# A change to a kernel

A Trainium2 kernel in raw Bass. Each change is traced through the code before it is run; then its result is given, and at the end why.

## The inputs

From the reference program:

~~~python
D_MODEL = 1024
BATCH = 1
SEQ = 512
DEPTH = 1
CHUNK = 64
SGU_BLOCK = 128
D_A = 1024
A_GROUPS = 8
A_GROUP_DIM = D_A // A_GROUPS
D_B = 1024
POOL_WINDOWS = (2, 4, 8, 16)
B_GROUPS = len(POOL_WINDOWS)
B_GROUP_DIM = D_B // B_GROUPS
D_C = 1024
CONV_WIDTH = 3
N_BRANCH = 3
SPLIT_SIZES = (D_A, D_A, D_A, D_B, D_B, D_C, D_C, D_C, D_C, N_BRANCH * D_MODEL)
N_IN = sum(SPLIT_SIZES)
SPLIT_OFFSETS = tuple(int(o) for o in np.cumsum(SPLIT_SIZES)[:-1])
RMS_EPS = 1e-6
LN_EPS = 1e-5
DEPTH_2 = 2
N_EVEN = (DEPTH_2 + 1) // 2
N_ODD = DEPTH_2 // 2
EPS = 1e-6
W_A = 1024
S5_GROUP = 16
S5_GROUPS = W_A // S5_GROUP
S5_STATE = 64
S5_DT_MIN = 1e-3
S5_DT_MAX = 1e-1
W_B = 1024
CONV_K = 31
EV_INNER = W_A + W_B
EV_IN = 2 * W_A + 3 * W_B
GLA_HEADS = 4
GLA_DV = 2048
GLA_DK = GLA_DV // 2
GLA_HK = GLA_DK // GLA_HEADS
GLA_HV = GLA_DV // GLA_HEADS
GLA_LOWRANK = 16
GLA_TAU = 16.0
GLA_CHUNK = 64
OD_IN = 2 * GLA_DK + 2 * GLA_DV + GLA_LOWRANK
_drawn_inputs = setup_inputs
def setup_inputs(seed=0):
    out = dict(first_inputs(seed))
    for name, value in second_inputs(seed + 1).items():
        if name != "x":
            out[name + "_2"] = value
    return out
def setup_inputs(seed=0):
    import zlib
    import numpy as np
    out = dict(_drawn_inputs(seed))
    spreads = {}
    factors = {'sgu_ln_g': 4.017,
     'sgu_ln_b': 8.0,
     'sgu_b': 3.22,
     'pool_b': 8.0,
     'conv_b': 8.0,
     's5_lambda_re_2': 200.0,
     's5_b_glu_2': 8.0,
     'conv_ln_b_2': 3.204,
     's5_lambda_im_2': 28.376,
     's5_log_dt_2': 30.528,
     's5_b_re_2': 38.88,
     's5_b_im_2': 39.656,
     's5_c_re_2': 39.024,
     's5_c_im_2': 38.84}
    for name, (base, spread) in spreads.items():
        noise = np.random.default_rng([zlib.crc32(name.encode()), seed]).standard_normal(out[name].shape)
        drawn = base * np.exp(spread * noise) if base else spread * noise
        out[name] = __import__('jax').numpy.asarray(drawn.astype(out[name].dtype))
    for name, factor in factors.items():
        out[name] = (out[name] * factor).astype(out[name].dtype)
    return out
~~~

## The kernel

This version passes the check below. Parts that the changes do not touch are left out, as marked.

~~~python
from contextlib import ExitStack
import numpy as np
import concourse.bass as bass
from concourse import mybir
F32 = mybir.dt.float32
F32R = mybir.dt.float32r
U32 = mybir.dt.uint32
ALU = mybir.AluOpType
ACT = mybir.ActivationFunctionType
P = 128
SEQ = 512
D = 1024
KT = D // P
TT = SEQ // P
NC = 512
RING = 4
SGU_GROUPS = 8
CHUNK = 64
POOL_WINDOWS = (2, 4, 8, 16)
PPAD = 16
CONV_K = 31
CPAD = CONV_K - 1
RMS_EPS = 1e-6
LN_EPS = 1e-5
S5_GROUP = 16
S5_STATE = 64
SEG, SEG_CH = 8, 16
T4 = 4
NCH = SEQ // T4
FB = 8
PAIRS = D // (2 * S5_GROUP)
PP = PAIRS - 8
HEADS = 4
HK = 256
HV = 512
LOWRANK = 16
GLA_TAU = 16.0
GCH = SEQ // CHUNK
TWO_PI = 2.0 * np.pi
PI_A = 6.28125
PI_B = float(np.float32(np.floor((TWO_PI - PI_A) * 2 ** 21) / 2 ** 21))
PI_C = float(np.float32(TWO_PI - PI_A - PI_B))
ROUND = 12582912.0
VEC = {n: i for i, n in enumerate(
    ["norm_g", "pool_b", "pool_scale", "conv_w0", "conv_w1", "conv_w2", "conv_b", "norm_pre0", "norm_pre1",
     "b_glu", "conv_b_2", "ln_g2", "ln_b2", "b_pw", "gla_norm_g"])}
VEC_CONV = 16
N_VEC = VEC_CONV + CONV_K
JOBS = []
def _add(name, chunks=0, side=0, a=0, d=0, lo=None):
    JOBS.append((name, chunks, side, a, d, lo))
def _section(name, a=0, d=0, chunks=4):
    for u in range(2):
        _add(f"{name}.{u}", chunks, 0, a, d)
# ... lines 55 to 110 left out
NAMES = [j[0] for j in JOBS]
def _sum(column, upto):
    return sum(j[column] for j in JOBS[:upto])
def chunks_before(name):
    return _sum(1, NAMES.index(name))
def used_after(name):
    return _sum(1, NAMES.index(name) + 1)
def side_after(name, k=0):
    i = NAMES.index(name)
    return _sum(2, i) + (k if k else JOBS[i][2])
def act_after(name, k=0):
    i = NAMES.index(name)
    return _sum(3, i) + (k if k else JOBS[i][3])
def dve_after(name, k=0):
    i = NAMES.index(name)
    return _sum(4, i) + (k if k else JOBS[i][4])
UNITS = [j[0] for j in JOBS if j[1]]
N_STATIC = _sum(1, len(JOBS))
HEAD_CHUNKS = 16
V_AT, R_AT, QK_AT = 0, 4, 8
HST = 5
HSEQ_ACT, HSEQ_DVE = 6, 12
def out_at(last):
    return QK_AT if last else QK_AT + 4
def head_base(h):
    return h * HEAD_CHUNKS + (N_STATIC + 4)
def loaded(h, at, last=False):
    before = 16 * (N_STATIC // RING) + 32
    return h * 80 + before + {V_AT: 16, R_AT: 32, QK_AT: 48 if last else 64, QK_AT + 4: 80}[at]
W_IN = {n: i * D for i, n in enumerate(
    ["a_u", "a_v", "a_z", "b_p", "b_z", "c_h", "c_b", "c_c", "c_z", "g0", "g1", "g2"])}
EV_IN = {n: i * D for i, n in enumerate(["a_in", "a_z2", "b_val", "b_gate", "b_z2"])}
class Order:
    def __init__(self, eng, sem):
        self.eng, self.sem, self.n, self.base = eng, sem, 0, 0
    def inc(self, instruction):
        instruction.then_inc(self.sem, 1)
        self.n += 1
        return self.n
    def wait(self, n=None):
        self.eng.wait_ge(self.sem, self.base + (self.n if n is None else n))
def three_branch_s5_gla_kernel(nc, a, out):
    ctx = ExitStack()
    with ctx:
        def sem(name):
            return ctx.enter_context(nc.semaphore(name))
        at = {}
        start = nc.sbuf_base + -nc.sbuf_base % 32
        def region(name, size):
            at[name] = region.top
            region.top += size
# ... lines 162 to 167 left out
        ctx.enter_context(nc.sbuf_tensor("arena", [P, (region.top - nc.sbuf_base + 3) // 4], F32))
        def put(name, where, shape, dt=F32, skip=0):
            return nc.alloc_sbuf_tensor_at(name, [P, *shape], dt, offset=at[where] + skip, align_bytes=4)
        WR = put("WR", "WR", [RING, 2, NC])
        WH = put("WH", "WH", [RING, 2, NC], F32R)
        WL = put("WL", "WL", [RING, 2, NC], F32R)
        HH = put("HH", "HH", [KT, SEQ], F32R)
        HL = put("HL", "HL", [KT, SEQ], F32R)
        YH = put("YH", "YH", [KT, SEQ], F32R)
        YL = put("YL", "YL", [KT, SEQ], F32R)
        ident = put("ident", "ident", [P])
        PRM = put("PRM", "PRM", [8 * N_VEC])
        TMP = put("TMP", "TMP", [2, NC])
        XN0 = put("XN0", "R1", [TT, D])
        V = put("V", "R1", [TT, D])
        CH = put("CH", "R1", [KT, PPAD + SEQ])
        U = put("U", "R2", [KT, SEQ])
        X = put("X", "R3", [TT, D])
        WIN = put("WIN", "R3", [3, PPAD + SEQ])
        M = put("M", "R4", [KT, SEQ])
        XN1 = put("XN1", "R4", [TT, D])
        G = put("G", "R5", [KT, SEQ])
        LNROWS = put("LNROWS", "R5", [2, D])
        SGW = put("SGW", "R5", [SGU_GROUPS, P], skip=8192)
        SGWT = put("SGWT", "R6", [SGU_GROUPS, P])
        SGB = put("SGB", "R6", [SGU_GROUPS, P], skip=4096)
        PW = put("PW", "R6", [4, 2, 256])
        FROW = put("FROW", "R6", [D])
        PR = put("PR", "R6", [3, P])
        GRE = put("GRE", "YH", [PAIRS, 5, S5_GROUP])
        GNI = put("GNI", "YH", [PAIRS, 5, S5_GROUP], skip=10240)
        TM = put("TM", "YH", [PAIRS, 64], skip=20480)
        CRAW = put("CRAW", "YH", [2, 4, P], skip=28672)
        KS = put("KS", "YH", [PAIRS // 2, T4, S5_GROUP], skip=28672)
        WST = put("WST", "R4", [2, PAIRS, T4, S5_GROUP])
        BRAW = put("BRAW", "R5", [2, PAIRS, S5_GROUP], skip=12288)
        WTS = put("WTS", "R3", [2, PAIRS, 64])
        PT = put("PT", "R3", [2, PAIRS, S5_GROUP])
        DT2 = put("DT2", "R3", [PAIRS, 64], skip=4096)
        LS = put("LS", "R6", [20, PAIRS], skip=1536)
        LAM = put("LAM", "LAM", [3, PAIRS])
        DCOL = put("DCOL", "SMALL", [PAIRS])
        INVC = put("INVC", "SMALL", [PPAD], skip=128)
        MJ = put("MJ", "SMALL", [4], skip=192)
# ... lines 212 to 214 left out
        STAT = put("STAT", "SMALL", [4, 4], skip=272)
        BNA = put("BNA", "SMALL", [4, 2], skip=336)
        EPS = put("EPS", "SMALL", [2], skip=368)
        BNS = put("BNS", "R6", [TT, 2, 6])
        CP = put("CP", "R1", [KT, CPAD + SEQ])
        UT = put("UT", "R2", [PAIRS, NCH])
        YA = put("YA", "R2", [KT, SEQ])
        WT = [put("WT_re", "R3", [PAIRS, P]), put("WT_im", "R5", [PAIRS, P])]
        VT = [put("VT_0", "R3", [2, PAIRS // 2, P]), put("VT_1", "HL", [2, PAIRS // 2, P])]
        T6 = [put("T6_0", "R5", [PAIRS // 2, P], skip=8192), put("T6_1", "R6", [PAIRS // 2, P])]
        X1 = put("X1", "R3", [TT, D])
        AS = put("AS", "R4", [2, 32, T4, S5_GROUP])
        AZ = put("AZ", "R4", [KT, SEQ])
        BZ = put("BZ", "R5", [KT, SEQ])
        XN2 = put("XN2", "R5", [TT, D])
        MU = put("MU", "R6", [SEQ])
        RS = put("RS", "R6", [SEQ])
        ONES = put("ONES", "R6", [P], skip=2048)
        GLUV = put("GLUV", "R6", [2, NC], skip=4096)
        GATEV = put("GATEV", "R4", [2, NC])
        SQ = put("SQ", "R3", [KT, SEQ])
        TAB = put("TAB", "R6", [2, PAIRS, SEG_CH])
        LAM64 = put("LAM64", "R6", [3, PAIRS], skip=4096)
        Q0 = put("Q0", "R6", [2, PAIRS, SEG_CH // 2], skip=4608)
        SEG1 = put("SEG1", "R5", [2, PAIRS, SEG])
        SEG2 = put("SEG2", "R5", [2, PAIRS, SEG], skip=2048)
        SEGV = put("SEGV", "R5", [2, 2, PAIRS - PP, SEG], skip=4096)
        FIX = put("FIX", "R5", [2, FB, SEG - 1, SEG_CH - 1])
        PROW0 = put("PROW0", "YL", [D])
        S = put("S", "YH", [2, PAIRS, NCH])
        YT = put("YT", "HH", [T4, D])
        YO = put("YO", "R2", [TT, D])
        YO2 = put("YO2", "R2", [TT, D])
        QK = put("QK", "R1", [4, SEQ])
        BC = put("BC", "R1", [2, SEQ], skip=8192)
        ET = put("ET", "R1", [2, SEQ], skip=12288)
        LWR = put("LWR", "R4", [KT, LOWRANK], skip=8192)
        LWH = put("LWH", "R4", [KT, P], F32R)
        LWL = put("LWL", "R4", [KT, P], F32R, skip=4096)
        QD = put("QD", "R4", [2, SEQ])
        KE = put("KE", "R4", [2, SEQ], skip=4096)
        KD1 = put("KD1", "R4", [2, TT, CHUNK], skip=8192)
        KTK = put("KTK", "R4", [TT, 2, P], skip=12288)
        PROW1 = put("PROW1", "R4", [D])
        V2 = put("V2", "R5", [TT, HV])
        RR = put("RR", "R5", [4, SEQ], skip=8192)
        ATS = put("ATS", "R6", [TT, P])
        CMASK = put("CMASK", "R6", [P], skip=2048)
        SMASK = put("SMASK", "R6", [2 * SEQ], skip=2560)
        GU = put("GU", "R6", [HK], skip=6656)
        LR = put("LR", "TMP", [SEQ])
        DEC = put("DEC", "TMP", [2, GCH], skip=2048)
        DD = put("DD", "TMP", [2, TT], skip=2112)
        OH = put("OH", "YH", [4, SEQ], F32R)
        OL = put("OL", "YH", [4, SEQ], F32R, skip=8192)
        ST = put("ST", "YL", [2, 2, HV])
        ON = put("ON", "YL", [TT, HV], skip=8192)
        KX = put("KX", "YL", [2, SEQ], skip=8192)
        QX = put("QX", "YL", [2, SEQ], skip=12288)
        PS = ctx.enter_context(nc.psum_tensor("PS", [P, 8, NC], F32))
        def bank(name, m):
            return PS[:, 4 * (NAMES.index(name) % 2) + m, :]
        d_wt = nc.dram_tensor("d_wt", [P, 2, PAIRS, P], F32, kind="Internal").ap()
        d_g = nc.dram_tensor("d_g", [P, 2, PAIRS, P], F32, kind="Internal").ap()
        d_tm = nc.dram_tensor("d_tm", [P, PAIRS, P], F32, kind="Internal").ap()
        d_x1 = nc.dram_tensor("d_x1", [SEQ, D], F32, kind="Internal").ap()
# ... lines 281 to 299 left out
        pool_rep = sem("pool_rep")
        sgw_masked = sem("sgw_masked")
        tmp_free = sem("tmp_free")
        ya_ready, d_ready, yb_ready, pads = sem("ya_ready"), sem("d_ready"), sem("yb_ready"), sem("pads")
        cpads = sem("cpads")
        x1_done, xn1, sq1, std1, sq2, std2 = (sem(n) for n in (
            "x1_done", "xn1", "sq1", "std1", "sq2", "std2"))
        states, conv_done = sem("states"), sem("conv_done")
        dve_states = sem("dve_states")
        carried, states_fixed = sem("carried"), sem("states_fixed")
        ya_final, z_cent, z_sq, z_norm, z_act, ones_in = (sem(n) for n in (
            "ya_final", "z_cent", "z_sq", "z_norm", "z_act", "ones_in"))
        sq3, std3, x2_done, sq4, std4, xn2 = (sem(n) for n in ("sq3", "std3", "x2_done", "sq4", "std4", "xn2"))
        lw_in, lw_zero, lw_hi, lw_lo, gla_consts = (sem(n) for n in (
            "lw_in", "lw_zero", "lw_hi", "lw_lo", "gla_consts"))
        gu_in = sem("gu_in")
        e_abs, g_scan, e_q, e_ke, e_d, dec_in, qd_done, kx_done, qx_done = (sem(n) for n in (
            "e_abs", "g_scan", "e_q", "e_ke", "e_d", "dec_in", "qd_done", "kx_done", "qx_done"))
        lr_out, g_out, kt_out, sc_out, d_out, o_out, ot_out = (sem(n) for n in (
# ... lines 319 to 327 left out
        def col(name, kt, n=1):
            c = 8 * VEC[name] + kt
            return PRM[:, c:c + n]
        def tokens(dram):
            return dram.rearrange("(t p) d -> p t d", p=P)
        def correction(b, ri, q, slot):
            seg = S[:, :, FB * b:FB * b + FB, :].rearrange("p r g (s j) -> p r g s j", j=SEG_CH)
            shape = [P, FB, SEG - 1, SEG_CH - 1]
            return (FIX[:, slot], seg[:, ri, :, 1:SEG, 0:SEG_CH - 1],
                    TAB[:, q, FB * b:FB * b + FB, 0:SEG_CH - 1].unsqueeze(2).to_broadcast(shape),
                    seg[:, ri ^ q, :, 0:SEG - 1, SEG_CH - 1:SEG_CH].to_broadcast(shape),
                    ALU.subtract if (ri, q) == (0, 1) else ALU.add)
        x_d = tokens(a["x"][0])
        ctx.enter_context(nc.allow_non_contiguous_dma(reason="small S5 tables, loaded once"))
        block = ctx.enter_context(nc.Block())
        @block.sync
        def _(sp):
# ... lines 345 to 350 left out
            for name, n in rows:
                src = a[name][0] if name == "conv_w" else a[name]
                sp.dma_start(PR[r0:r0 + 8 * n, 0, :], src.rearrange("k (r p) -> (k r) p", p=P)).then_inc(prm_in, 16)
                r0 += 8 * n
# ... lines 355 to 358 left out
            def halves_out(dst, src, which):
                for g in range(2):
                    half = slice(64 * g, 64 * g + 64)
                    sp.dma_start(dst[half, :, half], src(half)).then_inc(which, 16)
            def chunk(n, src, first=False):
                slot = n % RING
                if n >= RING:
                    sp.wait_ge(w_lo, n - RING + 1)
                sp.dma_start(WR[:, slot, :, :], src.rearrange("(k p) n -> p k n", p=P)).then_inc(w_loaded[slot], 16)
            def c_tables():
                for i, name in enumerate(("s5_c_re_2", "s5_c_im_2")):
                    src = a[name][0].rearrange("(t r g) p n -> r g p t n", r=8, g=2)
                    for r in range(8):
                        for g in range(2):
                            sp.dma_start(CRAW[16 * r:16 * r + 16, i, :, 64 * g:64 * g + 64], src[r, g]).then_inc(c_in, 16)
            def unit(name, src, col0):
                for q in range(4):
                    chunk(chunks_before(name) + q, src[q * 2 * P:(q + 1) * 2 * P, col0:col0 + NC])
            def section(name, src, col0, rows=D):
                n0 = chunks_before(name + ".0")
                per = rows // (2 * P)
                if n0 < RING:
                    for u in range(2):
                        if u:
                            c_tables()
                        for q in range(per):
                            chunk(n0 + u * per + q, src[q * 2 * P:(q + 1) * 2 * P, col0 + u * NC:col0 + (u + 1) * NC])
                    return
                with sp.Fori(0, 2) as u:
                    for q in range(per):
                        slot = q % RING
                        sp.wait_ge(w_lo, u * per + (n0 + q - RING + 1))
                        sp.dma_start(WR[:, slot, :, :],
                                     src[q * 2 * P:(q + 1) * 2 * P, bass.ds(u * NC + col0, NC)]
                                     .rearrange("(k p) n -> p k n", p=P)).then_inc(w_loaded[slot], 16)
# ... lines 394 to 408 left out
            sp.wait_ge(banks_dve, dve_after("w_t.3"))
            for ri in range(2):
                halves_out(d_wt[:, ri], lambda h: WTS[h, ri, :, :], s5_out)
            section("b_p", w_in, W_IN["b_p"])
            sp.wait_ge(lagged, 2)
# ... lines 414 to 438 left out
            sp.wait_ge(m_acc, 16)
            for ri in range(2):
                sp.dma_start(WT[ri][:, :, :].rearrange("p r n -> p (r n)"), d_wt[:, ri].rearrange("p r n -> p (r n)")).then_inc(wt_in, 16)
            section("a_in", ev_in, EV_IN["a_in"])
            unit("b_val.1", ev_in, EV_IN["b_val"] + NC)
            unit("b_gate.1", ev_in, EV_IN["b_gate"] + NC)
            sp.wait_ge(side_done, side_after("s5_z.3"))
            def vt_in_half(i):
                sp.dma_start(VT[i][:, :, :, :].rearrange("p r g n -> p r (g n)"),
                             d_g[:, :, 16 * i:16 * i + 16, :].rearrange("p r g n -> p r (g n)")).then_inc(vt_in, 16)
            def t6_in_half(i):
                sp.dma_start(T6[i][:, :, :].rearrange("p g n -> p (g n)"),
                             d_tm[:, 16 * i:16 * i + 16, :].rearrange("p g n -> p (g n)")).then_inc(t6_in, 16)
            vt_in_half(0)
            t6_in_half(0)
            section("a_z2", ev_in, EV_IN["a_z2"])
            section("b_z2", ev_in, EV_IN["b_z2"])
            unit("glu.0", a["s5_w_glu_2"][0], 0)
            sp.wait_ge(states_fixed, 2)
            t6_in_half(1)
            sp.wait_ge(weights_used, used_after("b_z2.1"))
            vt_in_half(1)
            unit("glu.1", a["s5_w_glu_2"][0], NC)
            ev_out = a["ev_w_out_2"][0]
            section("ev_a", ev_out[0:D, :], 0)
            sp.wait_ge(sq_used, KT)
            sp.dma_start(X1[:, :, :], tokens(d_x1)).then_inc(x1_in, 16)
            sp.wait_ge(ya_final, 8)
# ... lines 467 to 472 left out
            def head_chunk(n, j, pieces):
                sp.wait_ge(w_lo, n + (j - RING + 1))
                for c0, width, src in pieces:
                    sp.dma_start(WR[:, j % RING, :, c0:c0 + width],
                                 src.rearrange("(k p) n -> p k n", p=P)).then_inc(w_loaded[j % RING], 16)
            def in_rows(q, col, width):
                return od_in[q * 2 * P:(q + 1) * 2 * P, bass.ds(col, width)]
            def qk_in(n, h):
                for q in range(4):
                    head_chunk(n, q, [(0, HK, in_rows(q, h * HK, HK)), (HK, HK, in_rows(q, h * HK + HEADS * HK, HK))])
            def gu_rows(h):
                sp.dma_start(GU[0:LOWRANK, :], a["gla_w_gate_up_2"][0][:, bass.ds(h * HK, HK)]).then_inc(gu_in, 16)
                sp.dma_start(GU[LOWRANK:LOWRANK + 1, :], a["gla_b_gate_2"][0:1, bass.ds(h * HK, HK)]).then_inc(gu_in, 16)
# ... lines 486 to 511 left out
        def _(pool):
            seq = Order(pool, pool_seq)
            pool.memset(TMP[:, :, :], 0.0).then_inc(zeroed, 1)
            for i, name in enumerate(("s5_b_re_2", "s5_b_im_2")):
                pool.dma_start(BRAW[:, i, :, :], a[name][0].rearrange("(r g) n q -> (g n) r q", g=2)).then_inc(b_in, 16)
            seq.inc(pool.memset(ident[:, :], 0.0))
# ... lines 518 to 532 left out
            def tt(o, x, y, op):
                seq.wait()
                return seq.inc(pool.tensor_tensor(o, x, y, op))
            def ts(o, x, s1, s2, op0, op1):
                seq.wait()
                return seq.inc(pool.tensor_scalar(o, x, s1, s2, op0, op1))
# ... lines 539 to 580 left out
            def wide(row):
                return row.unsqueeze(2).to_broadcast([P, PAIRS, S5_GROUP])
# ... lines 583 to 585 left out
            def cmul(ore, oim, xre, xim, yre, yim, signs=(ALU.subtract, ALU.add)):
                tt(P0, xre, yre, ALU.mult)
                tt(P1, xim, yim, ALU.mult)
                tt(ore, P0, P1, signs[0])
                tt(P0, xim, yre, ALU.mult)
                tt(P1, xre, yim, ALU.mult)
                tt(oim, P0, P1, signs[1])
# ... lines 593 to 617 left out
            def dcol():
                return DCOL[:, :].unsqueeze(2).to_broadcast([P, PAIRS, 64])
            def eye(half):
                return ident[:, 64 * half:64 * half + 64].unsqueeze(1).to_broadcast([P, PAIRS, 64])
# ... lines 622 to 628 left out
            for ri in range(2):
                pool.tensor_copy(WST[:, ri, :, 0:T4 - 1, :],
                                 WST[:, ri, :, T4 - 1:T4, :].to_broadcast([P, PAIRS, T4 - 1, S5_GROUP])).then_inc(pool_rep, 1)
            pool.wait_ge(side_done, side_after("sgu.1"))
            pool.memset(CH[:, :, 0:PPAD], 0.0).then_inc(pads, 1)
# ... lines 634 to 644 left out
            n = 1
            while n < SEG_CH:
                by = [TAB[:, i, :, n - 1:n].to_broadcast([P, PAIRS, n]) for i in range(2)]
                x = [TAB[:, i, :, 0:n] for i in range(2)]
                q0, q1 = Q0[:, 0, :, 0:n], Q0[:, 1, :, 0:n]
                for i, (y0, y1, op) in enumerate(((by[0], by[1], ALU.subtract), (by[1], by[0], ALU.add))):
                    tt(q0, x[0], y0, ALU.mult)
                    tt(q1, x[1], y1, ALU.mult)
                    tt(TAB[:, i, :, n:2 * n], q0, q1, op)
                n *= 2
            for i in range(2):
                ts(LAM64[:, i, :].unsqueeze(2), TAB[:, i, :, SEG_CH - 1:SEG_CH], 1.0, None, ALU.mult, ALU.bypass)
            ts(LAM64[:, 2, :].unsqueeze(2), TAB[:, 1, :, SEG_CH - 1:SEG_CH], -1.0, None, ALU.mult, ALU.bypass)
            seq.wait()
            pool.wait_ge(banks_act, act_after("s5_z.3"))
            SV = S[:, :, :, :].rearrange("p r g (s j) -> p r g s j", j=SEG_CH)
            per_step = 4
            first = seq.n
            def chunk_of(v, j):
                return v[:, :, :, :, bass.ds(j, 1)].rearrange("p r g s j -> p r g (s j)")
            with pool.Fori(0, SEG_CH - 1) as j:
                seq.base, seq.n = j * per_step, first
                now, nxt = chunk_of(SV[:, :, 0:PP], j), chunk_of(SV[:, :, 0:PP], j + 1)
                nre, nim = chunk_of(SV[:, 0:1, 0:PP], j + 1), chunk_of(SV[:, 1:2, 0:PP], j + 1)
                pool.wait_ge(states, j + 1)
                seq.inc(pool.tensor_tensor(SEG1[:, :, 0:PP, :], LAM[:, 0:1, 0:PP].unsqueeze(3).to_broadcast([P, 2, PP, SEG]), now, ALU.mult))
                seq.inc(pool.tensor_tensor(SEG2[:, :, 0:PP, :], LAM[:, 1:3, 0:PP].unsqueeze(3).to_broadcast([P, 2, PP, SEG]), now, ALU.mult))
                seq.wait()
                seq.inc(pool.tensor_tensor(nxt, nxt, SEG1[:, :, 0:PP, :], ALU.add))
# ... lines 674 to 676 left out
                assert seq.n - first == per_step
            seq.base, seq.n = 0, first + per_step * (SEG_CH - 1)
            pool.wait_ge(states, SEG_CH)
            pool.wait_ge(dve_states, 1)
            for g in range(1, SEG):
                now, nxt = [S[:, :, :, SEG_CH * k - 1:SEG_CH * k] for k in (g, g + 1)]
                tt(ST1[:, :, :].unsqueeze(3), LAM64[:, 0:1, :].to_broadcast([P, 2, PAIRS]).unsqueeze(3), now, ALU.mult)
                tt(ST2[:, :, :].unsqueeze(3), LAM64[:, 1:3, :].unsqueeze(3), now, ALU.mult)
                tt(nxt, nxt, ST1[:, :, :].unsqueeze(3), ALU.add)
                tt(nxt[:, 1:2], nxt[:, 1:2], ST2[:, 0:1, :].unsqueeze(3), ALU.add)
                seq.wait()
                o = pool.tensor_tensor(nxt[:, 0:1], nxt[:, 0:1], ST2[:, 1:2, :].unsqueeze(3), ALU.add)
                if g < SEG - 1:
                    seq.inc(o)
                else:
                    o.then_inc(carried, 1)
            pool.wait_ge(carried, 1)
            for b in range(PAIRS // FB - 1):
                for q in range(2):
                    fix, into, by, end, op = correction(b, 0, q, 0)
                    tt(fix, by, end, ALU.mult)
                    seq.wait()
                    o = pool.tensor_tensor(into, into, fix, op)
                    if q == 0 or b < PAIRS // FB - 2:
                        seq.inc(o)
                    else:
                        o.then_inc(states_fixed, 1)
            pool.wait_ge(sq_used, KT)
            pool.wait_ge(z_norm, KT)
            pool.wait_ge(tmp_free, 32)
            seq.inc(pool.memset(CMASK[:, :], 1.0))
            seq.inc(pool.memset(ATS[:, :, :], 0.0))
            seq.inc(pool.memset(SMASK[:, :], 1.0))
            seq.inc(pool.memset(LR[0:32, :], 1.0))
            seq.wait()
            seq.inc(pool.affine_select(out=CMASK[:, :], in_=CMASK[:, :], compare_op=ALU.is_ge, fill=0.0, base=0,
# ... lines 713 to 720 left out
        def _(act):
# ... lines 722 to 729 left out
            def split(count=4):
                for n in range(state["chunk"], min(state["chunk"] + count, N_STATIC)):
                    act.wait_ge(w_loaded[n % RING], 16 * (n // RING + 1))
                    if n >= RING:
                        act.wait_ge(weights_used, n - RING + 1)
                    act.activation(WH[:, n % RING, :, :], WR[:, n % RING, :, :], ACT.Copy).then_inc(w_hi, 1)
                state["chunk"] = min(state["chunk"] + count, N_STATIC)
            def rms_tile(x, t, junk, sq, std):
                act.activation(junk, x, ACT.Square, accum_out=STAT[:, 0, t:t + 1]).then_inc(sq, 1)
                act.wait_ge(sq, t + 1)
                act.activation(STAT[:, 1, t:t + 1], STAT[:, 0, t:t + 1], ACT.Sqrt, scale=1.0 / D, bias=EPS[:, 0:1]).then_inc(std, 1)
            def turned(job, kt0, vec, before=None):
                for m in range(4):
                    act.wait_ge(side_done, side_after(job, m + 1))
                    act.activation(HH[:, kt0 + m, :], bank(job, m), ACT.Copy, scale=col(vec, kt0 + m)).then_inc(h_hi, 1)
            def hsplit(n, j0, count, value):
                for j in range(j0, j0 + count):
                    act.wait_ge(w_loaded[j % RING], value)
                    act.wait_ge(weights_used, n + (j - RING + 1))
                    act.activation(WH[:, j % RING, :, :], WR[:, j % RING, :, :], ACT.Copy).then_inc(w_hi, 1)
            def evac(job, outs, func, waits=None, inc=banks_act, **kw):
                act.wait_ge(weights_used if job in UNITS else side_done,
                            used_after(job) if job in UNITS else side_after(job))
                for m, o in enumerate(outs):
                    if waits:
                        waits(m)
                    extra = {k: v(m) for k, v in kw.items()}
                    act.activation(o, bank(job, m), func, **extra).then_inc(inc, 1)
            def via_tmp(job, func, to=TMP, **kw):
                act.wait_ge(weights_used, used_after(job))
                for m in range(4):
                    if state["hi"] >= 2:
                        act.wait_ge(tmp_free, state["hi"] - 1)
                    extra = {k: v(m) for k, v in kw.items()}
                    act.activation(to[:, state["hi"] % 2, :], bank(job, m), func, **extra).then_inc(banks_act, 1)
                    state["hi"] += 1
            def y_halves(ready, count, src, kts):
                for kt in kts:
                    act.wait_ge(ready, count(kt))
                    act.activation(YH[:, kt, :], src(kt), ACT.Copy).then_inc(y_hi, 1)
# ... lines 770 to 792 left out
            def v_free(m):
                act.wait_ge(side_done, side_after("h_t.1"))
# ... lines 795 to 927 left out
            split()
            via_tmp("b_gate.1", ACT.Sigmoid, GATEV)
            split()
            act.wait_ge(tmp_free, 24)
            evac("a_z2.0", [AZ[:, m, :] for m in range(4)], ACT.Silu)
            split()
            evac("a_z2.1", [AZ[:, 4 + m, :] for m in range(4)], ACT.Silu)
            split()
            split()
            act.wait_ge(states_fixed, 2)
            evac("b_z2.0", [BZ[:, m, :] for m in range(4)], ACT.Silu)
            act.wait_ge(side_done, side_after("s5_y.0"))
            evac("b_z2.1", [BZ[:, 4 + m, :] for m in range(4)], ACT.Silu)
            for i in range(2):
                act.wait_ge(side_done, side_after(f"s5_y.{i}"))
                for m in range(4):
                    kt = 4 * i + m
                    dst = YT[:, :, kt * P:(kt + 1) * P].rearrange("c t (x q) -> c x t q", q=S5_GROUP)
                    act.activation(dst, bank(f"s5_y.{i}", m).rearrange("p (x t q) -> p x t q", x=8, t=T4),
# ... lines 947 to 952 left out
            def ya_halves(kts):
                for kt in kts:
                    act.wait_ge(ya_final, kt + 1)
                    act.activation(HH[:, kt, :], YA[:, kt, :], ACT.Copy).then_inc(h_hi, 1)
# ... lines 957 to 1007 left out
            A, B = [PS[:, m, :] for m in range(4)], [PS[:, 4 + m, :] for m in range(4)]
            def qk_out(n, banks):
                act.wait_ge(weights_used, n)
                for m in range(4):
                    act.activation(QK[:, m, :], banks[m], ACT.Copy).then_inc(qk_copied, 1)
# ... lines 1013 to 1072 left out
        def _(dve):
            seq = Order(dve, dve_seq)
            state = {"chunk": 0, "via": 0}
            def split(count=4):
                for n in range(state["chunk"], min(state["chunk"] + count, N_STATIC)):
                    s = n % RING
                    dve.wait_ge(w_hi, n + 1)
                    dve.tensor_tensor(WL[:, s, :, :], WR[:, s, :, :], WH[:, s, :, :].bitcast(F32),
                                      ALU.subtract).then_inc(w_lo, 1)
                state["chunk"] = min(state["chunk"] + count, N_STATIC)
            def done(job):
                dve.wait_ge(weights_used if job in UNITS else side_done,
                            used_after(job) if job in UNITS else side_after(job))
            def tile_done(job, t, n0):
                if t < TT - 1:
                    dve.wait_ge(tiles_done, n0 + t + 1)
                else:
                    dve.wait_ge(weights_used, used_after(job))
            def rstd_tile(t):
                seq.inc(dve.reciprocal(STAT[:, 3, t:t + 1], STAT[:, 1, t:t + 1]))
                seq.wait()
            def rstd(k):
                seq.inc(dve.reciprocal(STAT[:, 3, :], STAT[:, k, :]))
                seq.wait()
            def turned(job, kt0, vec, version):
                for m in range(4):
                    kt = kt0 + m
                    dve.wait_ge(h_hi, 8 * version + kt + 1)
                    dve.scalar_tensor_tensor(HL[:, kt, :], bank(job, m), col(vec, kt), HH[:, kt, :].bitcast(F32),
                                             ALU.mult, ALU.subtract).then_inc(h_lo, 1)
            def hsplit(n, j0, count):
                for j in range(j0, j0 + count):
                    s = j % RING
                    dve.wait_ge(w_hi, n + (j + 1))
                    dve.tensor_tensor(WL[:, s, :, :], WR[:, s, :, :], WH[:, s, :, :].bitcast(F32),
                                      ALU.subtract).then_inc(w_lo, 1)
            def y_low(version, src, kts):
                for kt in kts:
                    dve.wait_ge(y_hi, 8 * version + kt + 1)
                    dve.tensor_tensor(YL[:, kt, :], src(kt), YH[:, kt, :].bitcast(F32), ALU.subtract).then_inc(y_lo, 1)
            def h_low(version, src, kts):
                for kt in kts:
                    dve.wait_ge(h_hi, 8 * version + kt + 1)
                    dve.tensor_tensor(HL[:, kt, :], src(kt), HH[:, kt, :].bitcast(F32), ALU.subtract).then_inc(h_lo, 1)
            def times_tmp(dsts, src=TMP):
                for i, (job, m, d) in enumerate(dsts):
                    dve.wait_ge(banks_act, act_after(job, m + 1))
                    dve.tensor_tensor(d, d, src[:, state["via"] % 2, :], ALU.mult).then_inc(tmp_free, 1)
                    state["via"] += 1
# ... lines 1122 to 1159 left out
            for i in range(4):
                done(f"w_t.{i}")
                for ri in range(2):
                    dve.tensor_copy(WTS[64:P, ri, 8 * i:8 * i + 8, :],
                                    bank(f"w_t.{i}", 2 * ri + 1)[64:P, :].rearrange("p (r n) -> p r n", r=8)).then_inc(banks_dve, 1)
            split()
            split()
# ... lines 1167 to 1181 left out
            def sgu_out(i):
                done(f"sgu.{i}")
                for m in range(4):
                    g = 4 * i + m
                    dve.tensor_tensor(TMP[:, m % 2, :].rearrange("p (n i) -> p n i", i=P),
                                      bank(f"sgu.{i}", m).rearrange("p (n i) -> p n i", i=P),
                                      SGB[:, g, :].unsqueeze(1).to_broadcast([P, TT, P]), ALU.add).then_inc(banks_dve, 1)
                    dve.wait_ge(banks_dve, dve_after(f"sgu.{i}", m + 1))
                    dve.tensor_tensor(U[:, g, :], U[:, g, :], TMP[:, m % 2, :], ALU.mult).then_inc(ya_ready, 1)
# ... lines 1191 to 1249 left out
            def merge(job, u, version=None):
                done(job)
                for m in range(4):
                    kt = 4 * u + m
                    dve.tensor_tensor(TMP[:, m % 2, :], bank(job, m), G[:, kt, :], ALU.mult).then_inc(banks_dve, 1)
                    dve.wait_ge(banks_dve, dve_after(job, m + 1))
                    dve.tensor_tensor(M[:, kt, :], M[:, kt, :], TMP[:, m % 2, :], ALU.add).then_inc(m_acc, 1)
                    if version and m:
                        h_low(version, lambda kt: M[:, kt, :], [kt - 1])
                if version:
                    h_low(version, lambda kt: M[:, kt, :], [4 * u + 3])
# ... lines 1261 to 1330 left out
            def taps():
                for kt0 in range(0, KT, 2):
                    for k in range(CONV_K):
                        for s in range(2):
                            yield kt0 + s, k, s
            todo = list(taps())
            conv = {"i": 0}
            def step_ops():
# ... lines 1339 to 1343 left out
                last = None
                for j in range(SEG_CH - 1):
                    now, nxt = sv[:, :, :, :, j], sv[:, :, :, :, j + 1]
                    if last:
# ... lines 1348 to 1362 left out
                    yield
                    seq.wait(max(second, third) if j < SEG_CH - 2 else None)
                    o = dve.tensor_tensor(nxt[:, 0:1], nxt[:, 0:1], w2[:, 1:2], ALU.add)
                    if j < SEG_CH - 2:
                        last = seq.inc(o)
                    else:
                        o.then_inc(dve_states, 1)
                    yield
            def convolve(n, steps=None):
                for kt, k, s in todo[conv["i"]:conv["i"] + n]:
                    w = PRM[:, 8 * (VEC_CONV + k) + kt:8 * (VEC_CONV + k) + kt + 1]
                    if k == 0:
                        if kt >= 2:
                            dve.wait_ge(conv_done, kt - 1)
                        conv[s] = seq.inc(dve.tensor_scalar(TMP[:, s, :], CP[:, kt, 0:SEQ], w, col("conv_b_2", kt), ALU.mult, ALU.add))
                    else:
                        seq.wait(conv[s])
                        last = k == CONV_K - 1
                        o = dve.scalar_tensor_tensor(CP[:, kt, CPAD:] if last else TMP[:, s, :], CP[:, kt, k:k + SEQ], w,
                                                     TMP[:, s, :], ALU.mult, ALU.add)
                        if last:
                            o.then_inc(conv_done, 1)
                        else:
                            conv[s] = seq.inc(o)
                    conv["i"] += 1
                    if steps:
                        next(steps, None)
            dve.wait_ge(tmp_free, 20)
            dve.wait_ge(m_acc, 16)
            def split_convolve(n, steps=None):
                for q in range(4):
                    convolve(n // 4, steps)
                    split(1)
            split_convolve(24)
            split_convolve(24)
            convolve(44)
            steps = step_ops()
            split_convolve(20, steps)
            split_convolve(12, steps)
            times_tmp([("b_gate.1", m, CP[:, 4 + m, CPAD:]) for m in range(4)], GATEV)
            dve.wait_ge(tmp_free, 24)
            split_convolve(20, steps)
            split_convolve(24, steps)
            for _ in steps:
                pass
            split_convolve(24)
            dve.wait_ge(carried, 1)
            steps = [(b, 1, q) for b in range(PAIRS // FB) for q in range(2)] + [(PAIRS // FB - 1, 0, q) for q in range(2)]
            for k, (b, ri, q) in enumerate(steps):
                if k >= 4 and k % 2 == 0 and k < 10:
                    split(1)
                fix, into, by, end, op = correction(b, ri, q, 1)
                seq.wait()
                seq.inc(dve.tensor_tensor(fix, by, end, ALU.mult))
                seq.wait()
                o = dve.tensor_tensor(into, into, fix, op)
                if k < len(steps) - 1:
                    seq.inc(o)
                else:
                    o.then_inc(states_fixed, 1)
            split(1)
            convolve(30)
            for i in range(2):
                for m in range(4):
                    kt = 4 * i + m
                    dve.wait_ge(y_hi, 24 + kt + 1)
                    src = bank(f"y_t.{i}", m).rearrange("p (t c) -> p t c", t=T4)
                    seq.inc(dve.tensor_copy(YA[:, kt, :].rearrange("p (c t) -> p t c", t=T4), src))
                    dve.tensor_tensor(YL[:, kt, :].rearrange("p (c t) -> p t c", t=T4), src,
                                      YH[:, kt, :].bitcast(F32).rearrange("p (c t) -> p t c", t=T4), ALU.subtract).then_inc(y_lo, 1)
            dve.wait_ge(side_done, side_after("s5_y.1"))
            dve.memset(ONES[:, :], 1.0 / D).then_inc(ones_in, 1)
            seq.wait()
            split_convolve(24)
            convolve(len(todo))
            for u in range(2):
                if u:
# ... lines 1440 to 1486 left out
            def x2_norm(t):
                dve.wait_ge(std4, t + 1)
                rstd_tile(t)
                dve.tensor_scalar(XN2[:, t, :], X1[:, t, :], STAT[:, 3, t:t + 1], None, ALU.mult).then_inc(xn2, 1)
# ... lines 1491 to 1510 left out
            A, B = [PS[:, m, :] for m in range(4)], [PS[:, 4 + m, :] for m in range(4)]
            hsplit(head_base(0), V_AT, 2)
            seq0 = seq.n
            def chunks4(v):
                return v.rearrange("p k (t c i) -> p k t c i", c=2, i=CHUNK)
# ... lines 1516 to 1559 left out
                def scale_rr(m):
                    dve.tensor_scalar(RR[:, m, :], RR[:, m, :], col("gla_norm_g", m), None, ALU.mult).then_inc(rr_in, 1)
# ... lines 1562 to 1623 left out
        def _(pe):
            state = {"n": 0}
            def free(name, skip=True):
                i = NAMES.index(name)
                if i < 2:
                    return
                prev = JOBS[i - 2]
                if _sum(3, i - 1):
                    pe.wait_ge(banks_act, _sum(3, i - 1))
                if _sum(4, i - 1):
                    pe.wait_ge(banks_dve, _sum(4, i - 1))
                if prev[5]:
                    pe.wait_ge(h_lo if prev[5][0] == "h" else y_lo, prev[5][1])
            halves = ((0, 0), (0, 1), (1, 0))
            def unit(n0, out_banks, acts, kt_ready, rows, tok=None, slot0=0, per=4, chunks=None, bank_ready=None,
                     by_tile=False):
                if by_tile:
                    for m in range(4):
                        for q in range(4):
                            if m == 0:
                                pe.wait_ge(w_lo, n0 + (q + 1))
                            for kk in range(2):
                                kt = 2 * q + kk
                                if m == 0:
                                    kt_ready(kt)
                                for i, (wi, ai) in enumerate(halves):
                                    mm = pe.matmul(out_banks[m], tok(acts(kt)[ai], m), (WH, WL)[wi][:, q, kk, :],
                                                   start=(kt == 0 and i == 0), stop=(kt == KT - 1 and i == 2))
                            if m == 3:
                                mm.then_inc(weights_used, 1)
                            elif q == 3:
                                mm.then_inc(tiles_done, 1)
                    return
                for q in chunks or range(per):
                    s = (slot0 + q) % RING
                    pe.wait_ge(w_lo, n0 + (q + 1))
                    for kk in range(2):
                        kt = 2 * q + kk
                        kt_ready(kt)
                        for m in range(4):
                            if bank_ready and kt == 0:
                                bank_ready(m)
                            for i, (wi, ai) in enumerate(halves):
                                w, x = (WH, WL)[wi], acts(kt)[ai]
                                if rows:
                                    st, mv = tok(x, m), w[:, s, kk, :]
                                else:
                                    st, mv = w[:, s, kk, m * P:(m + 1) * P], x
                                mm = pe.matmul(out_banks[m], st, mv, start=(kt == 0 and i == 0), stop=(kt == 2 * per - 1 and i == 2))
                    mm.then_inc(weights_used, 1)
            def tile(x, m):
                return x[:, m * P:(m + 1) * P]
            def strided(x, m):
                return x.rearrange("p (c j) -> p j c", j=T4)[:, m, :]
            def acts_of(hi, lo):
                return lambda kt: (hi[:, kt, :], lo[:, kt, :])
            def ready(s, version):
                return lambda kt: pe.wait_ge(s, 8 * version + min(kt, 7) + 1)
            H, Y = acts_of(HH, HL), acts_of(YH, YL)
            def section(name, acts, r, rows=False, tok=tile, per=4, units=(0, 1), by_tile=False):
                for u in units:
                    job = f"{name}.{u}"
                    free(job)
                    unit(chunks_before(job), [bank(job, m) for m in range(4)], acts, r if u == 0 else (lambda kt: None),
                         rows, tok, per=per, by_tile=by_tile and u == 1)
            def run(names, acts, r):
# ... lines 1690 to 1696 left out
                for p in prev:
                    if p:
                        pe.wait_ge(h_lo if p[0] == "h" else y_lo, p[1])
                with pe.Fori(0, len(names)) as s:
                    for u in range(2):
# ... lines 1702 to 1707 left out
            def turn(job, srcs, sem_=None):
                free(job)
                for m, four in enumerate(srcs):
                    for t, (src, wait) in enumerate(four):
                        if wait:
                            wait()
                        mm = pe.transpose(bank(job, m)[:, t * P:(t + 1) * P], src, ident[:, :])
                    mm.then_inc(side_done, 1)
            def turn_tokens(job, x, kt0, s):
                turn(job, [[(x[:, t, (kt0 + m) * P:(kt0 + m + 1) * P], lambda t=t: pe.wait_ge(s, t + 1)) for t in range(TT)]
                           for m in range(4)])
# ... lines 1719 to 1753 left out
            for i in range(2):
                free(f"k.{i}")
                for r in range(8):
                    for m in range(4):
                        oc, g = 2 * i + m // 2, m % 2
                        pr, half = 8 * oc + r, slice(64 * g, 64 * g + 64)
                        for ri, lags in enumerate((GRE, GNI)):
                            mm = pe.matmul(bank(f"k.{i}", m)[half, r * 64:(r + 1) * 64],
                                           WST[half, ri, pr, :, :].rearrange("p j q -> p (j q)"),
                                           lags[half, pr, 0:T4, :].rearrange("p l q -> p (l q)"),
                                           start=(ri == 0), stop=(ri == 1))
                mm.then_inc(side_done, 1)
            pe.wait_ge(v_done, 4)
# ... lines 1767 to 1814 left out
            for i in range(4):
                free(f"s5_z.{i}")
                pe.wait_ge(banks_act, act_after("s5_t.0" if i < 2 else "s5_t.1"))
                for m in range(4):
                    for r in range(4):
                        pr = 8 * i + 4 * (m % 2) + r
                        mm = pe.matmul(bank(f"s5_z.{i}", m)[:, r * P:(r + 1) * P], WT[m // 2][:, pr, :], UT[:, pr, :],
                                       start=True, stop=True)
                mm.then_inc(side_done, 1)
            section("b_val", H, ready(h_lo, 2), units=(1,))
            section("b_gate", H, ready(h_lo, 2), units=(1,))
            section("a_z2", H, ready(h_lo, 2))
            section("b_z2", H, ready(h_lo, 2))
            pe.wait_ge(states_fixed, 2)
            for i in range(2):
                free(f"s5_y.{i}")
                pe.wait_ge(t6_in, 16 * (i + 1))
                pe.wait_ge(vt_in, 16 * (i + 1))
                for r in range(PAIRS // 2):
                    pr = 16 * i + r
                    o = bank(f"s5_y.{i}", r // 4)[:, (r % 4) * P:(r % 4 + 1) * P]
                    pe.matmul(o, UT[:, pr, :], T6[i][:, r, :], start=True, stop=False)
                    pe.matmul(o, S[:, 0, pr, :], VT[i][:, 0, r, :], start=False, stop=False)
                    mm = pe.matmul(o, S[:, 1, pr, :], VT[i][:, 1, r, :], start=False, stop=True)
                mm.then_inc(side_done, 1)
            for i in range(2):
# ... lines 1841 to 1860 left out
            A, B = [PS[:, m, :] for m in range(4)], [PS[:, 4 + m, :] for m in range(4)]
# ... lines 1862 to 1866 left out
            for kt in range(KT):
                for i, (wi, ai) in enumerate(halves):
                    mm = pe.matmul(A[0], (LWH, LWL)[wi][:, kt, :], (HH, HL)[ai][:, kt, :],
                                   start=(kt == 0 and i == 0), stop=(kt == KT - 1 and i == 2))
            mm.then_inc(lr_out, 1)
            unit(N_STATIC, B, H, nowait, False, chunks=(3,))
            pe.wait_ge(banks_act, act_after("lr"))
            def head(h, last):
# ... lines 1875 to 1901 left out
                def delta(t):
                    for k in range(2):
                        mm = pe.matmul(B[2 * (t % 2) + k], KTK[:, t, k, :], V2[:, t, :], start=True, stop=True)
                    mm.then_inc(d_out, 1)
# ... lines 1906 to 1933 left out
                O = acts_of(OH, OL)
                o_ready = lambda kt: pe.wait_ge(o_lo, h * 4 + (kt + 1))
                free_b = None if last else lambda m: pe.wait_ge(qk_copied, h * 4 + (4 + m + 1))
                if last:
                    pe.wait_ge(st_done, h * HST + HST)
# ... lines 1939 to 1944 left out
def kernel(**inputs):
# ... lines 1946 to 1951 left out
    for name in inputs:
        v = _np.ascontiguousarray(inputs[name])
        arrays[f"in_{name}_dram"] = v
        args[name] = nc.dram_tensor(f"in_{name}_dram", v.shape, _mybir.dt.from_np(v.dtype), kind="ExternalInput").ap()
    out = nc.dram_tensor("out_0_dram", (1, SEQ, D), _mybir.dt.float32, kind="ExternalOutput").ap()
# ... lines 1957 to 1960 left out
~~~

## The check

Each version is built for the chip and then run in the instruction-level simulator with its race detector on. The run must end, and the outputs must be finite and agree with the reference within bounds. A version can fail by a data race, a semaphore race, a deadlock, NaN or inf, wrong values, a read of memory that it has not written, or a refusal by the build. The simulator fills memory that was never written with NaN and refuses most reads of bytes that still belong to an earlier tile. The race detector takes semaphore waits and drains, with what follows from them, as order. Queue order serves between TensorE's matmuls and transposes, except in the row-tile case below; on another engine it does not order a compute instruction's write after an earlier compute instruction's read, whatever the distance. It also counts as data races, when nothing orders them, two engines on one PSUM bank and 32-partition quadrant, reads included; two matmuls from different row tiles of one tiling mode into one bank and quadrant; and two Pool instructions in which different Q7 cores both read or both write the same 16 partitions, the cores being counted from each operand's start partition. A wait on an engine's compute instruction covers its earlier compute instructions. Most reads of SBUF or PSUM bytes last written under another tensor's name are refused, padding included.

## Change 1, to the kernel above

~~~diff
--- before.py
+++ after.py
@@ -27,7 +27,10 @@
 SEG, SEG_CH = 8, 16
 T4 = 4
 NCH = SEQ // T4
-FB = 8
+FB = 4
+FIX_POOL = [(b, 0) for b in range(6)]
+FIX_DVE = [(b, 1) for b in range(8)] + [(6, 0), (7, 0)]
+FIX_HALF = 4
 PAIRS = D // (2 * S5_GROUP)
 PP = PAIRS - 8
 HEADS = 4
@@ -239,7 +242,7 @@
         SEG1 = put("SEG1", "R5", [2, PAIRS, SEG])
         SEG2 = put("SEG2", "R5", [2, PAIRS, SEG], skip=2048)
         SEGV = put("SEGV", "R5", [2, 2, PAIRS - PP, SEG], skip=4096)
-        FIX = put("FIX", "R5", [2, FB, SEG - 1, SEG_CH - 1])
+        FIX = put("FIX", "R6", [2, FB, SEG - 1, SEG_CH - 1], skip=4608)
         PROW0 = put("PROW0", "YL", [D])
         S = put("S", "YH", [2, PAIRS, NCH])
         YT = put("YT", "HH", [T4, D])
@@ -454,7 +457,7 @@
             section("a_z2", ev_in, EV_IN["a_z2"])
             section("b_z2", ev_in, EV_IN["b_z2"])
             unit("glu.0", a["s5_w_glu_2"][0], 0)
-            sp.wait_ge(states_fixed, 2)
+            sp.wait_ge(states_fixed, 4)
             t6_in_half(1)
             sp.wait_ge(weights_used, used_after("b_z2.1"))
             vt_in_half(1)
@@ -691,16 +694,17 @@
                 else:
                     o.then_inc(carried, 1)
             pool.wait_ge(carried, 1)
-            for b in range(PAIRS // FB - 1):
+            for n, (b, ri) in enumerate(FIX_POOL):
                 for q in range(2):
-                    fix, into, by, end, op = correction(b, 0, q, 0)
+                    fix, into, by, end, op = correction(b, ri, q, 0)
                     tt(fix, by, end, ALU.mult)
                     seq.wait()
                     o = pool.tensor_tensor(into, into, fix, op)
-                    if q == 0 or b < PAIRS // FB - 2:
+                    if q and n in (FIX_HALF - 1, len(FIX_POOL) - 1):
+                        o.then_inc(states_fixed, 1)
+                        pool.wait_ge(states_fixed, 1)
+                    else:
                         seq.inc(o)
-                    else:
-                        o.then_inc(states_fixed, 1)
             pool.wait_ge(sq_used, KT)
             pool.wait_ge(z_norm, KT)
             pool.wait_ge(tmp_free, 32)
@@ -934,7 +938,7 @@
             evac("a_z2.1", [AZ[:, 4 + m, :] for m in range(4)], ACT.Silu)
             split()
             split()
-            act.wait_ge(states_fixed, 2)
+            act.wait_ge(carried, 1)
             evac("b_z2.0", [BZ[:, m, :] for m in range(4)], ACT.Silu)
             act.wait_ge(side_done, side_after("s5_y.0"))
             evac("b_z2.1", [BZ[:, 4 + m, :] for m in range(4)], ACT.Silu)
@@ -1405,23 +1409,22 @@
             split_convolve(24, steps)
             for _ in steps:
                 pass
-            split_convolve(24)
+            split_convolve(8)
             dve.wait_ge(carried, 1)
-            steps = [(b, 1, q) for b in range(PAIRS // FB) for q in range(2)] + [(PAIRS // FB - 1, 0, q) for q in range(2)]
-            for k, (b, ri, q) in enumerate(steps):
-                if k >= 4 and k % 2 == 0 and k < 10:
-                    split(1)
-                fix, into, by, end, op = correction(b, ri, q, 1)
-                seq.wait()
-                seq.inc(dve.tensor_tensor(fix, by, end, ALU.mult))
-                seq.wait()
-                o = dve.tensor_tensor(into, into, fix, op)
-                if k < len(steps) - 1:
-                    seq.inc(o)
-                else:
-                    o.then_inc(states_fixed, 1)
-            split(1)
-            convolve(30)
+            for n, (b, ri) in enumerate(FIX_DVE):
+                for q in range(2):
+                    fix, into, by, end, op = correction(b, ri, q, 1)
+                    seq.wait()
+                    seq.inc(dve.tensor_tensor(fix, by, end, ALU.mult))
+                    seq.wait()
+                    o = dve.tensor_tensor(into, into, fix, op)
+                    if q and n in (FIX_HALF - 1, len(FIX_DVE) - 1):
+                        o.then_inc(states_fixed, 1)
+                        dve.wait_ge(states_fixed, 1)
+                    else:
+                        seq.inc(o)
+            split()
+            convolve(46)
             for i in range(2):
                 for m in range(4):
                     kt = 4 * i + m
@@ -1825,9 +1828,9 @@
             section("b_gate", H, ready(h_lo, 2), units=(1,))
             section("a_z2", H, ready(h_lo, 2))
             section("b_z2", H, ready(h_lo, 2))
-            pe.wait_ge(states_fixed, 2)
             for i in range(2):
                 free(f"s5_y.{i}")
+                pe.wait_ge(states_fixed, 2 * (i + 1))
                 pe.wait_ge(t6_in, 16 * (i + 1))
                 pe.wait_ge(vt_in, 16 * (i + 1))
                 for r in range(PAIRS // 2):
~~~

### Trace

1. The hunks, in order.
 - Constants: `FB` 8 to 4. New lists: `FIX_POOL` (6 pairs), `FIX_DVE` (14 pairs), `FIX_HALF = 4`.
 - `FIX` moves from R5 at 0 to R6 at 4608.
 - SP: the wait ahead of `t6_in_half(1)` goes from `states_fixed` 2 to 4.
 - Pool: the correction loop runs over `FIX_POOL`, with two increments of `states_fixed` and a wait for 1 after each.
 - ACT: the wait before `b_z2.0` becomes `carried` 1.
 - DVE: `split_convolve(8)`, a loop over `FIX_DVE` with two increments and waits for 1, then `split()` and `convolve(46)`.
 - PE: `states_fixed` 2 and then 4, inside the s5_y loop.

2. Coverage with FB = 4. PAIRS = 1024/32 = 32, so there are 8 blocks b and two parts ri, 16 corrections in all. Pool takes (0..5, 0). DVE takes (0..7, 1), then (6,0) and (7,0). That is 6 + 10 = 16, each once. `FIX_DVE` has 8 + 2 = 10 entries rather than the 14 written in step 1; step 1 is corrected here. DVE therefore increments at n = 3 and n = 9, Pool at n = 3 and n = 5.

3. Does one engine's correction disturb the other's? Each reads `seg[:, ri ^ q, :, 0:SEG - 1, SEG_CH - 1:SEG_CH]`, that is column 15, and writes columns `0:SEG_CH - 1`, 0 to 14, of its own (b, ri). Column 15 is final after the carry loop, and both engines wait for `carried` 1. No overlap arises.

4. Space and the new place of FIX. Size is 2·4·7·15·4 = 3360 bytes, so R6 4608 to 7968; slot 1 begins at 6288. T6_1 fills R6 0 to 8192, so the region holds it. TAB ends at 4096 and LAM64 at 4480. Q0 covers 4608 to 6656. Q0's last reads are Pool instructions counted in `seq`, and `seq.wait()` precedes the carry loop; DVE starts after `carried`, which follows. FIX is written by the multiply before it is read. That closes the move at its start.

5. Who overwrites FIX? `t6_in_half(1)` waits for `states_fixed` 4. Only four increments exist (two Pool, two DVE), so 4 means every correction is complete. GLUV (R6 4096 on) belongs to the glu jobs, which come after s5_y. Pool's SMASK (2560 to 6656) meets slot 0, but stands behind `sq_used`, `z_norm` and `tmp_free`. No fault found at this end.

6. ACT's weaker wait. BZ lies in R5, where SEG1, SEG2 and SEGV remain. Pool passes `pool.wait_ge(states, SEG_CH)` and `dve_states` before the carry loop that raises `carried`, so `carried` 1 orders those scratch accesses. FIX has left R5. T6_0 sits at 8192 and up, which only `b_z2.1` touches, after `act.wait_ge(side_done, side_after("s5_y.0"))`. The weaker wait is sufficient.

7. DVE counts. Before: 24 taps and 4 splits, then splits at k = 4, 6, 8 and one more, then 30 taps: 54 taps, 8 splits. Now: 8 taps and 4 splits, then `split()` with 4, then 46 taps: 54 and 8. Could the later split block? The FIX loop needs only `carried`, `seq` and `states_fixed`; nothing in it depends on PE's b_z2. ACT's two `split()` calls come before its wait. SP's chunks wait on `w_lo`, which DVE raises after the loop. No cycle.

8. Now the increments. Pool, n = 3, q = 1: `o.then_inc(states_fixed, 1)` then `pool.wait_ge(states_fixed, 1)`. DVE does the same at its n = 3. Both engines start from `carried` 1, and neither waits for the other inside its loop. Question: does the wait for 1 mean the engine's own increment?
 - Pool has run 4 pairs × 4 instructions when it arrives; so has DVE. Each instruction covers 4·7·15 = 420 elements. The Trainium skill's GPSIMD page puts a two-input elementwise instruction at about twice the Vector time, so DVE probably increments first, unless its 8 taps and splits delay it.
 - If DVE is first, the semaphore stands at 1 when Pool has only issued its last `into` addition. Pool's wait passes on DVE's increment.
 - If Pool is first, DVE's wait passes on Pool's increment in the same way.
 Either order leaves one wait for 1 that two unordered increments can meet.

9. What does a false pass allow? Pool at n = 4 calls `tt(fix, by, end, ALU.mult)`: its `seq.wait()` counts instructions in `pool_seq`, and the addition of n = 3, q = 1 is not among them. So the multiply writes FIX slot 0 while that addition may still read it, and queue order does not order a write after an earlier read here. That is a possible data race following from the semaphore fault.

10. The PE wait. `pe.wait_ge(states_fixed, 2 * (i + 1))` for i = 0 asks for 2. It is meant as one half from each engine: S pairs 0 to 15, blocks 0 to 3, both parts. Value 2 is also reached by Pool's n = 3 and n = 5 with no DVE increment, or by DVE's n = 3 and n = 9 with none from Pool. In the first case the S[:, 1] matmuls read blocks that DVE is still correcting. The old code had one increment per engine, so 2 meant both. For i = 1, 4 is exact. The same semaphore race appears a second time here, with a data race on S possible on some schedules.

11. Is anything ordering Pool's second increment after DVE's first? Between n = 3 and n = 5 Pool waits only on `seq` and `states_fixed` 1, which its own increment satisfies. Nothing ties the two.

12. Build questions. Operands keep their earlier ranks, with 4 in place of 8 blocks; FIX is F32 in SBUF for both engines. No refusal shows. The body of `step_ops` is partly left out and does not bear on these counts.

13. Weighing. The certain fault is that `states_fixed` has two independent incrementers, while waits for 1 on Pool and DVE, and for 2 on PE, can be met by different increments. It holds on every schedule and is met at the first halves' waits, before PE reads S. The data races on FIX and S depend on which engine is ahead, so they rank second. Wrong values would be further off, since the actual timing may well be benign. The forecast is a failure reported as a semaphore race on `states_fixed`, with a data race the next likeliest report.

Verdict before the run: it fails with a semaphore race (chance of passing: 4 in 100).

### Result

The version failed with a semaphore race.

~~~text
SemaphoreRace: Pool (I-1874) increments semaphore 179:states_fixed from 1 to 2 and is not ordered after DVE (I-4886)'s wait for it >= 1, which can be met by DVE (I-4884) (incremented it to 1) and also by this update: on hardware the wait may pass after either.
~~~

## Trying a fix

Step 8 found it: DVE (I-4886)'s wait for `states_fixed` >= 1 can be met by DVE (I-4884) or Pool (I-1874). Step 10 found PE's ambiguous 2. Pool keeps semaphore 179; DVE's halves must count separately, here as 2 and 3 on `dve_states`, avoiding another semaphore.

~~~diff
--- before.py
+++ after.py
@@ -458,5 +458,6 @@
             section("b_z2", ev_in, EV_IN["b_z2"])
             unit("glu.0", a["s5_w_glu_2"][0], 0)
-            sp.wait_ge(states_fixed, 4)
+            sp.wait_ge(states_fixed, 2)
+            sp.wait_ge(dve_states, 3)
             t6_in_half(1)
             sp.wait_ge(weights_used, used_after("b_z2.1"))
@@ -703,5 +704,5 @@
                     if q and n in (FIX_HALF - 1, len(FIX_POOL) - 1):
                         o.then_inc(states_fixed, 1)
-                        pool.wait_ge(states_fixed, 1)
+                        pool.wait_ge(states_fixed, 1 if n < FIX_HALF else 2)
                     else:
                         seq.inc(o)
@@ -1420,6 +1421,6 @@
                     o = dve.tensor_tensor(into, into, fix, op)
                     if q and n in (FIX_HALF - 1, len(FIX_DVE) - 1):
-                        o.then_inc(states_fixed, 1)
-                        dve.wait_ge(states_fixed, 1)
+                        o.then_inc(dve_states, 1)
+                        dve.wait_ge(dve_states, 2 if n < FIX_HALF else 3)
                     else:
                         seq.inc(o)
@@ -1831,5 +1832,6 @@
             for i in range(2):
                 free(f"s5_y.{i}")
-                pe.wait_ge(states_fixed, 2 * (i + 1))
+                pe.wait_ge(states_fixed, i + 1)
+                pe.wait_ge(dve_states, i + 2)
                 pe.wait_ge(t6_in, 16 * (i + 1))
                 pe.wait_ge(vt_in, 16 * (i + 1))
~~~

Each semaphore now has one incrementing engine, whose second half follows its wait on the first. DVE's new counts on `dve_states` also follow `carried`, hence Pool's wait for 1. PE needs 1 and 2, then 2 and 3; SP needs both totals. The remaining risks are a left-out use of either semaphore, and a data race from the moved `FIX` or ACT's earlier `BZ` write that the first fault hid. The printed orders cover both placements, so passing is likely. Chance of passing: 85 in 100.

The patched version passed the check.

The run confirms that counting Pool on `states_fixed` and DVE on `dve_states` clears the report and that the check finds no other fault; the patched version was not run on a chip. It cures the fault and gives up none of the change. That no left-out line uses `dve_states` otherwise was a guess, which the pass supports. The new PE and SP waits were not tested alone.

## Why change 1 failed

The deciding rule behind the message: an increment that a wait does not count, and that could meet it instead, must be ordered after that wait, or after the increments that the wait counts. Pool's first increment is ordered neither after DVE's wait for 1 nor after DVE's increment.

Before the change, each engine raised `states_fixed` once, at its last correction, and PE, SP and ACT waited for 2, a total that needed both. The earlier additions were counted on each engine's own `seq`.

By the code a chip could be harmed: two Pool increments would let the `s5_y.0` matmuls read `S[:, 1]` before DVE has corrected it. Whether real timing reaches that order is not run. The wait that the message names guards little beyond reuse of `FIX` slot 1.

The trace in hindsight. Step 8 decided it. The message names DVE's wait, which DVE's own increment met in the run and which Pool's could have met instead, the second of step 8's two cases. Step 10's doubt about PE's wait is not in the message, but the patch changes that wait too. Step 9's race on FIX was not reported; in the patched version each local wait counts its own engine's increments. The trace passed over the waits after the last pairs: a wait for 1 is already met there by the first half's increment, so it does not cover the last addition. The patch raises them to 2 on Pool and 3 on DVE.

False: step 1, "`FIX_DVE` (14 pairs)"; the list has 8 + 2 = 10, as step 2 corrects. The 16 corrections, the 3360 bytes ending at 7968, and the 54 taps and 8 splits recount correctly. Step 8's guess that DVE "probably increments first" matches the reported run.

To carry over. When two engines increment one semaphore, check for every wait whether some other mix of increments reaches the same value. A total is safe when it needs all of the increments, or when each one that it does not count is ordered after the wait or after those that it counts.
